# A change to a kernel

A Trainium2 kernel in Tile. Each change is traced through the code before it is run; then its result is given, and at the end why.

## The inputs

From the reference program:

~~~python
D_MODEL = 2048
BATCH = 1
SEQ = 256
DEPTH = 1
MIX_WIDTH = D_MODEL
HEAD_DIM = 128
ATTN_WIDTH = MIX_WIDTH // 2
ATTN_HEADS = ATTN_WIDTH // HEAD_DIM
POOL_WIDTH = MIX_WIDTH - ATTN_WIDTH
POOL_WINDOWS = (2, 4, 8, 16)
POOL_GROUPS = len(POOL_WINDOWS)
POOL_GROUP_WIDTH = POOL_WIDTH // POOL_GROUPS
IN_WIDTH = 3 * ATTN_WIDTH + POOL_WIDTH
MOBA_BLOCK = 256
MOBA_TOPK = 3
Q_CHUNK = 64
REL_BUCKETS = 32
REL_MAX_DIST = 1024
D_FF = 256 * ((8 * D_MODEL // 3 + 255) // 256)
CONV_WIDTH = 3
EPS = 1e-6
NEG = -1e30
kernel_name = 'hybrid_moba_pool_convffn'
_drawn_inputs = setup_inputs
def setup_inputs(seed: int = 0) -> dict:
    key = jax.random.key(seed)
    ks = jax.random.split(key, 16)
    f32 = jnp.float32
    nrm = lambda k, shape, s: jax.random.normal(k, shape, f32) * s
    return {
        'x': nrm(ks[0], (BATCH, SEQ, D_MODEL), 1.0),
        'attn_norm_g': 1.0 + nrm(ks[1], (DEPTH, D_MODEL), 0.02),
        'w_in': nrm(ks[2], (DEPTH, D_MODEL, IN_WIDTH), D_MODEL ** -0.5),
        'q_norm_g': 1.0 + nrm(ks[3], (DEPTH, HEAD_DIM), 0.02),
        'k_norm_g': 1.0 + nrm(ks[4], (DEPTH, HEAD_DIM), 0.02),
        'rel_bias': nrm(ks[5], (ATTN_HEADS, REL_BUCKETS), 0.5),
        'pool_w': nrm(ks[6], (DEPTH, POOL_GROUPS, POOL_GROUP_WIDTH, POOL_GROUP_WIDTH), POOL_GROUP_WIDTH ** -0.5),
        'pool_scale': 1.0 + nrm(ks[7], (DEPTH, POOL_WIDTH), 0.1),
        'w_out': nrm(ks[8], (DEPTH, MIX_WIDTH, D_MODEL), MIX_WIDTH ** -0.5),
        'ffn_norm_g': 1.0 + nrm(ks[9], (DEPTH, D_MODEL), 0.02),
        'w_up': nrm(ks[10], (DEPTH, D_MODEL, 2 * D_FF), D_MODEL ** -0.5),
        'conv_w': nrm(ks[11], (DEPTH, CONV_WIDTH, 2 * D_FF), CONV_WIDTH ** -0.5),
        'conv_b': nrm(ks[12], (DEPTH, 2 * D_FF), 0.01),
        'w_down': nrm(ks[13], (DEPTH, D_FF, D_MODEL), D_FF ** -0.5),
    }
def setup_inputs(seed=0):
    import zlib
    import numpy as np
    out = dict(_drawn_inputs(seed))
    spreads = {}
    factors = {'attn_norm_g': 4.403, 'q_norm_g': 8.0, 'k_norm_g': 8.0, 'ffn_norm_g': 4.177, 'conv_b': 8.0}
    for name, (base, spread) in spreads.items():
        noise = np.random.default_rng([zlib.crc32(name.encode()), seed]).standard_normal(out[name].shape)
        drawn = base * np.exp(spread * noise) if base else spread * noise
        out[name] = __import__('jax').numpy.asarray(drawn.astype(out[name].dtype))
    for name, factor in factors.items():
        out[name] = (out[name] * factor).astype(out[name].dtype)
    return out
~~~

## The kernel

This version passes the check below.

~~~python
from contextlib import ExitStack
import numpy as np
import concourse.bass as bass
import concourse.tile as tile
from concourse import mybir
from concourse._compat import with_exitstack
F32 = mybir.dt.float32
F32R = mybir.dt.float32r
AF = mybir.ActivationFunctionType
OP = mybir.AluOpType
AX = mybir.AxisListType
P = 128
D = 2048
S = 256
NT = S // P
HD = 128
NH = 8
KT = D // P
DFF = 5632
NF = DFF // P
WINDOWS = (2, 4, 8, 16)
EPS = 1e-6
NEG = -1e30
L = 384
CH = 2048
HALF = CH // 2
AHEAD = 5
FROM = 36
AFTER_DOWN = (97, 145)
RAWS = 4
C_FFN, C_PS, C_QG, C_KG, C_CW, C_CB = 0, 16, 24, 25, 26, 26 + 3 * 2 * NF
NPAR = C_CB + 2 * NF
OK = (0, 4, 12, 8)
WOFF = ((32, 32), (16, 36))
THIRDS = ((0, 8), (8, 16), (16, 22))
SEVEN = 2 * (2 * ((1, 2, 3, 4, 5, 6, 7),),) + (((0, 1, 2, 3, 4), (0, 1, 2, 3)),)
EARLY = (16, 27, 37, 38, 40, 42, 44)
PLACES = ((2, 2.5, 3, 3.5, 4, 4.5, 5, 6, 6.5), (0, 0.5, 1, 1.5, 2, 2.5, 3, 4, 4.5, 5, 6, 6.5), (0, 0.5, 1, 1.5, 2, 2.5, 3, 3.5, 4))
def out_order(blocks, pools):
    a, b, *rest = blocks
    return [a[0], a[1], pools[0], b[0], pools[1], b[1], *a[2:], *b[2:]] + [h for c in rest for h in c]
def down_order(size, sevens):
    return [*sevens, *(j for j in range(size) if j not in sevens)]
def plan():
    rows = [(k, i) for i, k in enumerate(24 * ["tok"] + 25 * ["feat"])]
    makes, t = list(EARLY), 0
    for (g0, g1), sevens, places in zip(THIRDS, SEVEN, PLACES):
        c = rows[-1][1] + 1
        makes += [len(rows) + 4 * int(p) + (5 if p % 1 else 2) for p in places]
        rows += [("feat", c + i) for i in range(4 * (g1 - g0))]
        c = rows[-1][1] + 1
        for nb in range(2):
            for i, j in enumerate(down_order(g1 - g0, sevens[nb])):
                seven = j in sevens[nb]
                if seven:
                    rows.append(("sum", t))
                    t += 1
                rows.append(("rest" if seven else "tok", c + nb * (g1 - g0) + i))
    assert len(makes) == t, (len(makes), t)
    return rows, makes
def bucket(n):
    if n < 16:
        return n
    k = 0
    while n ** 16 >= 16 ** 16 * 64 ** (k + 1):
        k += 1
    return min(16 + k, 31)
@with_exitstack
def layer(ctx: ExitStack, tc: tile.TileContext, xT, wts, mix, par, rel_d, ident_d, icnt_d, out):
    nc = tc.nc
    ctx.enter_context(tc.manual_schedule())
    keep = ctx.enter_context(tc.tile_pool(name="keep", bufs=1))
    wpool = ctx.enter_context(tc.tile_pool(name="wpool", bufs=3))
    mm = ctx.enter_context(tc.tile_pool(name="mm", bufs=2, space=bass.MemoryType.PSUM))
    sm = ctx.enter_context(tc.tile_pool(name="sm", bufs=2, space=bass.MemoryType.PSUM))
    dram = ctx.enter_context(tc.tile_pool(name="dram", bufs=1, space=bass.MemoryType.DRAM))
    ectx = ExitStack()
    early = ectx.enter_context(tc.tile_pool(name="early", bufs=1))
    def acc(name):
        return mm.tile([P, 2, 512], F32, name=name, tag="acc")
    def aux(name):
        return mm.tile([P, 512], F32, name=name, tag="aux", bufs=2)
    def small(name):
        return sm.tile([P, 512], F32, name=name, tag="small")
    pv = keep.tile([P, NPAR], F32, name="pv")
    def col(c):
        return pv[:, c:c + 1]
    raws, wparts = {}, {}
    rows, makes = plan()
    mixed = [dram.tile([P, CH], F32, name=f"mixed{i}", tag=f"mixed{i}") for i in range(len(makes))]
    order = [r for c in range(len(rows)) for r in [c] + [("make", i) for i, m in enumerate(makes) if m == c]][4:]
    def width(c):
        return 1536 if rows[c][0] == "rest" else CH
    late, free, place = {}, [f"raw{i}" for i in range(RAWS)], {}
    def raw_tile(c):
        tag = place[c] = free.pop(0)
        pool = wpool if tag != f"raw{RAWS}" else late["pool"]
        return pool.tile([P, CH], F32, name="raw", tag=tag, bufs=1)
    def load(c, lo=0, n=None, queue=None):
        if c not in raws:
            raws[c] = raw_tile(c)
        if isinstance(c, tuple):
            src, n = mix[c[1]], CH
        else:
            kind, i = rows[c]
            src, n = (mixed if kind == "sum" else wts)[i], n or width(c)
        s = slice(lo, lo + n)
        (queue or nc.sync).dma_start(raws[c][:, s], src[:, s])
    def split_piece(c, lo, n):
        if c not in wparts:
            wparts[c] = high_tile(c), low_tile(c)
        wh, wl = (w[:, lo:lo + n] for w in wparts[c])
        w = raws[c][:, lo:lo + n]
        nc.scalar.activation(wh, w, AF.Copy)
        nc.vector.tensor_tensor(wl, w, wh.bitcast(F32), op=OP.subtract)
    def high_tile(c):
        o = WOFF[rows[c][0] == "feat"][0]
        return wpool.tile([P, CH + 64], F32R, name="wh", tag="wh", bufs=4)[:, o:o + CH]
    def low_tile(c):
        o = WOFF[rows[c][0] == "feat"][1]
        return wpool.tile([P, CH + 64], F32R, name="wl", tag="wl")[:, o:o + CH]
    def split_half(u):
        split_piece(u // 2, (u % 2) * HALF, HALF)
        if u % 2:
            release(u // 2)
    def split(c):
        split_piece(c, 0, CH)
        release(c)
    def high(c):
        wparts[c] = w, = (high_tile(c)[:, :width(c)],)
        nc.scalar.activation(w, raws[c][:, :width(c)], AF.Copy)
    def low(c):
        wh, = wparts[c]
        wl = low_tile(c)[:, :width(c)]
        nc.vector.tensor_tensor(wl, raws[c][:, :width(c)], wh.bitcast(F32), op=OP.subtract)
        wparts[c] = wh, wl
        release(c)
    def make(i):
        r = raws.pop(("make", i))
        t3, t2, t4 = (r[:, k * 512:(k + 1) * 512] for k in (0, 2, 3))
        nc.vector.tensor_tensor(r[:, :1024], r[:, :1024], r[:, 512:1536], op=OP.add)
        nc.vector.tensor_tensor(t2, t3, t2, op=OP.add)
        nc.vector.tensor_tensor(t4, t2, t4, op=OP.add)
        nc.sync.dma_start(mixed[i], r)
        later(2, lambda: refill(("make", i)))
    def half(u):
        c, k = where[u]
        parts = wparts.pop(c) if k else wparts[c]
        return tuple(w[:, k * HALF:(k + 1) * HALF] for w in parts)
    def release(c):
        raws.pop(c)
        refill(c)
    def refill(c):
        free.append(place.pop(c))
        load_next()
    def load_next():
        if order:
            c = order.pop(0)
            if not isinstance(c, tuple) and c < KT // 2:
                load_xT(2 * c, 2 * c + 2)
            load(c)
    def val_half(u, ps):
        ks = (u,) if u < KT - 2 else (KT - 2, KT - 1)
        parts = [half(k) for k in ks] if u < KT - 1 else st.pop("val")
        if u == KT - 2:
            st["val"] = parts
        if u == 0:
            (wh, wl), = parts
            for lo, n in FIRST:
                b, ws = lo // 512, slice(lo, lo + n)
                for a, w in ((0, wh), (1, wh), (0, wl)):
                    for t in range(NT):
                        nc.tensor.matmul(ps[b][:, t, lo % 512:lo % 512 + n], xh[:, 0, a, t * P:(t + 1) * P], w[:, ws],
                                         start=(a == 0 and w is wh and lo % 512 == 0), stop=False,
                                         skip_group_check=True)
            return
        for b in (0, 1) if u < KT - 2 else (u - KT + 2,):
            for k, (wh, wl) in zip(ks, parts):
                for t in range(NT):
                    ws, ts = slice(b * 512, (b + 1) * 512), slice(t * P, (t + 1) * P)
                    for n, (a, w) in enumerate(((0, wh), (0, wl), (1, wh))):
                        nc.tensor.matmul(ps[b][:, t, :], xh[:, k, a, ts], w[:, ws], start=False,
                                         stop=(k == KT - 1 and n == 2), skip_group_check=True)
    def tok_half(u, act, k0, ps, first, last):
        wh, wl = half(u)
        for k in range(2):
            for t in range(NT):
                ws, ts = slice(k * 512, (k + 1) * 512), slice(t * P, (t + 1) * P)
                for n, (a, w) in enumerate(((0, wh), (0, wl), (1, wh))):
                    nc.tensor.matmul(ps[:, t, :], act[:, k0 + k, a, ts], w[:, ws],
                                     start=(first and k == 0 and n == 0),
                                     stop=(last and k == 1 and n == 2))
    def feat_mm(ps, wh, wl, act, ks, first, last):
        for n, (ws, k) in enumerate(ks):
            if first == "apart" and n == 0:
                for a in range(2):
                    nc.tensor.matmul(ps[:, a * S:(a + 1) * S], wh[:, ws], act[:, k, a, :],
                                     start=(a == 0), stop=False, skip_group_check=True)
            else:
                nc.tensor.matmul(ps, wh[:, ws], act[:, k, :, :],
                                 start=(bool(first) and n == 0), stop=False, skip_group_check=True)
            nc.tensor.matmul(ps[:, S:], wl[:, ws], act[:, k, 0, :], start=False,
                             stop=(last and n == len(ks) - 1), skip_group_check=True)
    def feat_sum(ps, wh, wl, act, ks, first, last):
        for n, (ws, k) in enumerate(ks):
            for i, (w, a) in enumerate(((wh, 0), (wh, 1), (wl, 0))):
                nc.tensor.matmul(ps, w[:, ws], act[:, k, a, :], start=(first and n == 0 and i == 0),
                                 stop=(last and n == len(ks) - 1 and i == 2))
    def feat_half(u, act, k0, ps, first, last, mm=feat_mm):
        wh, wl = half(u)
        for m in range(2):
            mm(ps[m], wh, wl, act,
               [(slice(k * 256 + m * P, k * 256 + (m + 1) * P), k0 + k) for k in range(4)],
               "apart" if first and m == 0 and rows[where[u][0]][1] in AFTER_DOWN else first, last)
    xh = keep.tile([P, KT, 2, S], F32R, name="xh", tag="h")
    xboth = keep.tile([P, KT + 2 * KT * S], F32, name="xboth", tag="c")
    xin = xboth[:, KT:KT + KT * S].rearrange("p (k t) -> p k t", t=S)
    xsq = xboth[:, KT + KT * S:].rearrange("p (a n) -> p a n", a=4)
    ident = keep.tile([P, P], F32, name="ident")
    ones = keep.tile([P, P], F32, name="ones")
    def load_xT(k0, k1, queue=None):
        c = slice(KT + k0 * S if k0 else 0, KT + k1 * S)
        (queue or nc.sync).dma_start(xboth[:, c], xT[:, c])
    def x_split(k0, k1):
        for k in range(k0, k1):
            g = xboth[:, k:k + 1]
            nc.scalar.activation(xh[:, k, 0, :], xin[:, k, :], AF.Copy, scale=g)
            nc.vector.scalar_tensor_tensor(xh[:, k, 1, :], xin[:, k, :], g,
                                           xh[:, k, 0, :].bitcast(F32), op0=OP.mult, op1=OP.subtract)
    nc.vector.memset(ones, 1.0)
    PAD = 16
    rel = early.tile([NH, 32], F32, name="rel")
    rsb = early.tile([NH, L], F32, name="rsb", tag="e", bufs=3)
    icnt = early.tile([P, 4, 16], F32, name="icnt")
    v = early.tile([P, NT, NH * HD], F32, name="v")
    pa = [early.tile([P, 2, PAD + S], F32, name=f"pa{i}") for i in range(3)]
    for t_ in pa:
        nc.gpsimd.memset(t_[:, :, :PAD], 0.0)
    nc.gpsimd.memset(rsb, NEG)
    ps = small("ps_start")
    for _ in range(8):
        nc.tensor.matmul(ps[:, :P], ones, ones, start=True, stop=True)
    def x_first():
        hi, lo = xh[:, 0, 0, :], xh[:, 0, 1, :]
        nc.vector.tensor_scalar(hi, xin[:, 0, :], xboth[:, :1], None, op0=OP.mult)
        nc.vector.scalar_tensor_tensor(lo, xin[:, 0, :], xboth[:, :1], hi.bitcast(F32), op0=OP.mult, op1=OP.subtract)
    FIRST = ((0, 256), (256, 256), (512, 512))
    nc.scalar.preload_act_table_set("natural_log_exp_and_others")
    load_xT(0, 1)
    for lo, n in FIRST:
        load(0, lo, n)
    load_xT(1, 2, nc.gpsimd)
    load(0, HALF, 512, nc.gpsimd)
    load(0, HALF + 512, 512)
    for k in (2, 3):
        load_xT(k, k + 1)
        load(1, (k % 2) * HALF, HALF)
    load_xT(4, 6)
    load(2, 0, HALF)
    load(2, HALF, HALF)
    load_xT(6, 8)
    load(3)
    x_first()
    for lo, n in FIRST:
        split_piece(0, lo, n)
    x_split(1, 2)
    split_piece(0, HALF, 512)
    split_piece(0, HALF + 512, 512)
    release(0)
    x_split(2, 3)
    split_piece(1, 0, 512)
    split_piece(1, 512, 512)
    for k in range(3, AHEAD):
        x_split(k, k + 1)
        split_half(k)
    band = dram.tile([NH, 32, L], F32, name="band")
    def load_consts():
        nc.sync.dma_start(pv, par)
        nc.sync.dma_start(rel, rel_d)
        nc.sync.dma_start(ident, ident_d)
    def load_late():
        nc.sync.dma_start(icnt, icnt_d)
    def bias_rows():
        nc.gpsimd.tensor_copy(rsb[:, S - 16:S], rel[:, 16:])
        ns = [bucket(n) for n in range(S)]
        for b in range(16, ns[-1] + 1):
            n0 = ns.index(b)
            n1 = n0 + ns.count(b)
            nc.gpsimd.tensor_copy(rsb[:, S - n1:S - n0], rel[:, 31 - b:32 - b].to_broadcast([NH, n1 - n0]))
        nc.gpsimd.dma_start(band, rsb[:, None, :].to_broadcast([NH, 32, L]))
    def bias_tile(h0, queue):
        t = early.tile([P, 4, S], F32, name="T", tag="T")
        for q in range(0, P, 32):
            src = bass.AP(tensor=band.tensor, offset=band.offset + h0 * 32 * L + P - 1 - q,
                          ap=[[L - 1, 32], [32 * L, 4], [1, S]])
            queue.dma_start(t[q:q + 32], src)
        return t
    def rsqrt(dst, t, n, pool, tag):
        s, r = tag if isinstance(tag, tuple) else (pool.tile([P, n], F32, name="rs" + i, tag=tag + i)
                                                   for i in ("_s", "_r"))
        nc.scalar.activation(s, t, AF.Ln)
        nc.scalar.activation(r, s, AF.Exp, scale=-0.5)
        nc.vector.tensor_tensor(s, r, r, op=OP.mult)
        nc.vector.scalar_tensor_tensor(s, s, -0.5, t, op0=OP.mult, op1=OP.mult)
        nc.vector.scalar_tensor_tensor(dst, s, 1.5, r, op0=OP.add, op1=OP.mult)
    def mean_sq(dst, ps):
        nc.vector.tensor_scalar(dst, ps, 1.0 / D, EPS, op0=OP.mult, op1=OP.add)
    def row_scale(dst, sq, pool):
        ps = small("ps_row")
        nc.tensor.matmul(ps[:, :S], ones, sq, start=True, stop=True)
        t = pool.tile([P, S], F32, name="trow", tag="trow")
        mean_sq(t, ps[:, :S])
        rsqrt(dst, t, S, pool, "w")
        return t
    st = {}
    qs = keep.tile([P, 1], F32, name="qs")
    e1 = keep.tile([P, NT], F32, name="e1")
    rrow = keep.tile([P, S], F32, name="rrow", tag="rrow")
    def square(a):
        nc.scalar.activation(xsq[:, a, :], xin[:, 4 * a:4 * a + 4, :], AF.Square)
    def add_squares(a, b, n):
        nc.vector.tensor_tensor(xsq[:, a, :n], xsq[:, a, :n], b, op=OP.add)
    def stats1():
        sq = xsq[:, 0, :S]
        t1 = early.tile([P, NT], F32, name="t1")
        trow = row_scale(rrow, sq, early)
        for t in range(NT):
            nc.vector.tensor_tensor_reduce(sq[:, t * P:(t + 1) * P], trow[:, t * P:(t + 1) * P], ident, 1.0, 0.0,
                                           op0=OP.mult, op1=OP.add, accum_out=t1[:, t:t + 1])
        nc.vector.tensor_scalar(e1, t1, EPS, None, op0=OP.mult)
        nc.vector.scalar_tensor_tensor(qs, col(C_QG), HD ** -0.5, col(C_KG), op0=OP.mult, op1=OP.mult)
    def v_evac(ps, b):
        nc.scalar.activation(v[:, :, b * 512:(b + 1) * 512], ps, AF.Copy)
    def raw_heads(ps, name):
        n = early.tile([P, NT * 4, HD], F32, name=name + "n", tag="hn", bufs=3)
        nc.scalar.activation(n, ps.rearrange("p t (h d) -> p (t h) d", d=HD), AF.Copy)
        return n
    def head_norm(n, name):
        sq = early.tile([P, NT * 4, HD], F32, name="sq", tag="sq")
        nc.scalar.activation(sq, n, AF.Square)
        m = early.tile([P, NT * 4], F32, name="m", tag="m")
        nc.vector.tensor_reduce(m, sq, axis=AX.X, op=OP.add)
        for t in range(NT):
            nc.vector.tensor_scalar(m[:, t * 4:t * 4 + 4], m[:, t * 4:t * 4 + 4], 1.0 / HD,
                                    e1[:, t:t + 1], op0=OP.mult, op1=OP.add)
        r = early.tile([P, NT * 4], F32, name="hr", tag="hr")
        rsqrt(r, m, NT * 4, early, "h")
        nc.vector.tensor_tensor(n, n, r[:, :, None].to_broadcast([P, NT * 4, HD]), op=OP.mult)
        return turn(n.rearrange("p n d -> p (n d)"), name, NT * 4)
    def turn(src, name, n):
        x = early.tile([P, 4, n, 32], F32, name=name + "x", tag="hn" if n == 8 else "ex", bufs=3 if n == 8 else 2)
        nc.vector.transpose(x.rearrange("p j n b -> p n j b"), src.rearrange("p (n j b) -> p n j b", j=4, b=32))
        return x, dram.tile([P, 4 * n * 32], F32, name=name + "d", tag=name + "d")
    def store(xd, queue):
        x, d = xd
        queue.dma_start(d, x.rearrange("p j n b -> p (j n b)"))
    def land(dst, xd, n, queue):
        d = xd[1]
        for j in range(4):
            src = bass.AP(tensor=d.tensor, offset=d.offset + j * n * 32,
                          ap=[[4 * n * 32, 32], [32 * 4 * n * 32, 4], [1, n * 32]])
            queue.dma_start(dst[32 * j:32 * j + 32].rearrange("a i n b -> a i (n b)"), src)
    def head_T(d, name, tag):
        dst = early.tile([P, 4, NT * 4, 32], F32, name=name, tag=tag, bufs=3 if tag == "hn" else 1)
        land(dst, d, NT * 4, nc.gpsimd if tag == "hn" else nc.sync)
        return dst
    def gains(b):
        q = early.tile([P, NT * 4, 4, 32], F32, name="qT", tag="qT")
        nc.scalar.activation(q, st["qT", b].rearrange("p i n b -> p n i b"), AF.Copy, scale=qs)
        st["qT", b] = q.rearrange("p n i b -> p n (i b)")
    hst = {}
    HALVES = ((0, slice(0, P)), (1, slice(P, L)))
    def scores(h, qT, kT, T):
        j = h % 4
        ps = small("ps_s")
        for t, s in HALVES:
            nc.tensor.matmul(ps[:, s], qT[:, 4 * t + j, :], kT[:, :, j:4 * t + j + 1:4, :].rearrange("p i t b -> p t i b"),
                             start=(t == 0), stop=True, skip_group_check=True)
        e = early.tile([P, L], F32, name="e", tag="e", bufs=3)
        mx = early.tile([P, 4], F32, name="mx", tag="mx", bufs=3)
        for t, s in HALVES:
            nc.vector.tensor_tensor_reduce(e[:, s], ps[:, s], T[:, j, (1 - t) * P:], 1.0, NEG, op0=OP.add, op1=OP.max,
                                           accum_out=mx[:, t:t + 1])
        nc.vector.tensor_scalar(mx[:, :2], mx[:, :2], -1.0, None, op0=OP.mult)
        hst[h] = e, mx
        def exps():
            for t, s in HALVES:
                nc.scalar.activation(e[:, s], e[:, s], AF.Exp, bias=mx[:, t:t + 1], accum_out=mx[:, 2 + t:3 + t])
        deferred.append(exps)
    def normalise(h):
        e, mx = hst[h]
        nc.vector.reciprocal(mx[:, 2:4], mx[:, 2:4])
        for t, s in HALVES:
            nc.vector.scalar_tensor_tensor(e[:, s], e[:, s], mx[:, 2 + t:3 + t], rrow[:, :(t + 1) * P],
                                           op0=OP.mult, op1=OP.mult)
    def probs_turn(h):
        hst[h] = turn(hst[h][0], f"e{h}", 3)
    def probs_T(h):
        d = hst[h]
        eT = early.tile([P, 4, 3, 32], F32, name="eT", tag="eT", bufs=3)
        land(eT, d, 3, nc.gpsimd)
        hst[h] = eT
    def head_out(h):
        eT = hst.pop(h)
        ps = aux("ps_av")
        hs = slice(h * HD, (h + 1) * HD)
        nc.tensor.matmul(ps[:, :S], v[:, 0, hs], eT[:, :, :2, :].rearrange("p i c b -> p c i b"),
                         start=True, stop=False, skip_group_check=True)
        nc.tensor.matmul(ps[:, P:S], v[:, 1, hs], eT[:, :, 2, :], start=False, stop=True, skip_group_check=True)
        if "cat" not in st:
            st["cat"] = keep.tile([P, KT, 2, S], F32R, name="cat", tag="c")
        cat = st["cat"]
        nc.scalar.activation(cat[:, h, 0, :], ps[:, :S], AF.Copy)
        nc.vector.tensor_tensor(cat[:, h, 1, :], ps[:, :S], cat[:, h, 0, :].bitcast(F32), op=OP.subtract)
    def add_halves(dst, ps):
        nc.scalar.activation(dst, ps[:, :, S:], AF.Copy)
        while pending:
            pending.pop(0)()
        nc.vector.tensor_tensor(dst, ps[:, :, :S], dst, op=OP.add)
    def pool_window(ps, g):
        s = early.tile([P, 2, S], F32, name="pst", tag=("sq", "hn")[g % 2], bufs=(1, 3)[g % 2])
        add_halves(s, ps)
        nc.vector.tensor_tensor(pa[0][:, :, PAD:], s, rrow[:, None, :].to_broadcast([P, 2, S]), op=OP.mult)
        st["win", g] = s
    def window_sums(g, d, n):
        for _ in range(n):
            if d == WINDOWS[g]:
                return
            i = d.bit_length()
            cur, nxt = pa[0 if d == 1 else 1 + i % 2], pa[1 + (i + 1) % 2]
            nc.vector.tensor_tensor(nxt[:, :, PAD:], cur[:, :, PAD:], cur[:, :, PAD - d:PAD + S - d], op=OP.add)
            d *= 2
    def window_mean(g):
        s = st["win", g]
        cur = pa[1 + WINDOWS[g].bit_length() % 2]
        w = WINDOWS[g]
        nc.vector.tensor_tensor(cur[:, :, PAD:PAD + w], cur[:, :, PAD:PAD + w],
                                icnt[:, g:g + 1, :w].to_broadcast([P, 2, w]), op=OP.mult)
        nc.vector.scalar_tensor_tensor(s, cur[:, :, PAD:], 1.0 / w, pa[0][:, :, PAD:], op0=OP.mult, op1=OP.subtract)
    def pool_mixed(g):
        s = st.pop(("win", g))
        c = slice(8 + 2 * g, 10 + 2 * g)
        nc.scalar.activation(st["cat"][:, c, 0, :], s, AF.Copy)
        nc.vector.tensor_tensor(st["cat"][:, c, 1, :], s, st["cat"][:, c, 0, :].bitcast(F32), op=OP.subtract)
    def pool_half(u, g0):
        wh, wl = half(u)
        cat = st["cat"]
        for i in range(2):
            g = g0 - i
            ps = [(small if i else aux)("ps_pool")[:, :S] for m in range(2)]
            for m in range(2):
                feat_sum(ps[m], wh, wl, cat,
                         [(slice((2 * i + k) * 256 + m * P, (2 * i + k) * 256 + (m + 1) * P), 8 + 2 * g + k)
                          for k in range(2)], True, True)
            st["pool", i] = ps
        for i in range(2):
            g, ps = g0 - i, st.pop(("pool", i))
            parts = [(8 + 2 * g + m, ps[m], col(C_PS + 2 * g + m)) for m in range(2)]
            for k, src, gc in parts:
                nc.scalar.activation(cat[:, k, 0, :], src, AF.Copy, scale=gc)
            for k, src, gc in parts:
                nc.vector.scalar_tensor_tensor(cat[:, k, 1, :], src, gc, cat[:, k, 0, :].bitcast(F32),
                                               op0=OP.mult, op1=OP.subtract)
    steps, hooks, pre, deferred = [], [], {}, []
    hold, splits, now, agenda, firsts, pending = set(), [], [0], {}, {}, []
    where = []
    def later(n, f):
        agenda.setdefault(now[0] + n, []).append(f)
    def tok_block(post):
        box = {}
        for i in range(8):
            def run(u, i=i):
                if i == 0:
                    box["ps"] = acc("ps_tok")
                tok_half(u, xh, 2 * i, box["ps"], i == 0, i == 7)
                if i == 7:
                    post(box["ps"])
            steps.append([run])
    def feat_block(act, ks, post, final=False):
        box, runs = {}, []
        for i, k0 in enumerate(ks):
            def run(u, i=i, k0=k0):
                if i == 0:
                    box["acc"] = None if final else acc("ps_feat")
                    box["ps"] = [small("ps_feat")[:, :S] if final else box["acc"][:, m, :] for m in range(2)]
                feat_half(u, act(), k0, box["ps"], i == 0, i == len(ks) - 1, feat_sum if final else feat_mm)
                if i == len(ks) - 1:
                    post(box["ps"] if final else box["acc"])
            runs.append([run])
        return runs
    def after(u, f):
        hooks.append((u, f))
    XK = (0, 4, 8, 12)
    box_v = []
    for k in range(KT):
        def run(u):
            if u == 0:
                box_v.extend(acc("ps_val") for _ in range(2))
            val_half(u, box_v)
            if u >= KT - 2:
                nm = "kq"[u - KT + 2]
                st[nm, 0] = raw_heads(box_v[u - KT + 2], nm + "0")
        steps.append([run])
    for nm in "kq":
        tok_block(lambda ps, nm=nm: st.__setitem__((nm, 1), raw_heads(ps, nm + "1")))
    for b in range(2):
        tok_block(lambda ps, b=b: v_evac(ps, b))
    for g in (3, 2, 1, 0):
        steps += feat_block(lambda: xh, XK, lambda ps, g=g: pool_window(ps, g))
        e = len(steps)
        if g:
            after(e, lambda g=g: window_sums(g, 1, 2))
            after(e + 1, lambda g=g: (window_sums(g, 4, 2), window_mean(g)))
            after(e + 2, lambda g=g: pool_mixed(g))
        else:
            after(e, lambda g=g: (window_sums(g, 1, 1), window_mean(g)))
            after(e + 1, lambda g=g: deferred.append(lambda: pool_mixed(g)))
    for u in range(AHEAD, 8):
        pre[u - AHEAD] = lambda u=u: x_split(u, u + 1)
    for k in range(8, KT, 2):
        pre[k - 4] = lambda k=k: x_split(k, k + 2)
    for a in range(4):
        after(3 * a + 3, lambda a=a: square(a))
    after(7, lambda: add_squares(0, xsq[:, 1, :], 4 * S))
    after(13, lambda: add_squares(2, xsq[:, 3, :], 4 * S))
    after(14, lambda: add_squares(0, xsq[:, 2, :], 4 * S))
    after(15, lambda: (add_squares(0, xsq[:, 0, 2 * S:], 2 * S), add_squares(0, xsq[:, 0, S:2 * S], S)))
    after(2, load_consts)
    after(17, stats1)
    after(15, load_late)
    after(17, bias_rows)
    after(23, lambda: st.__setitem__(("T", 0), bias_tile(0, nc.gpsimd)))
    for b in range(2):
        for nm, u0, u1 in (("k", (19, 26)[b], (23, 41)[b]), ("q", (22, 36)[b], (26, 39)[b])):
            after(u0, lambda nm=nm, b=b: (st.__setitem__((nm, b), head_norm(st[nm, b], f"{nm}{b}")),
                                          store(st[nm, b], nc.gpsimd)))
            after(u1, lambda nm=nm, b=b: st.__setitem__(
                (nm + "T", b), head_T(st[nm, b], nm + "T", "kT" if nm == "k" else "hn")))
        after((31, 47)[b], lambda b=b: gains(b))
        for j in range(4):
            h = 4 * b + j
            u, ul, uo = ((32, 35, 40), (40, 44, 48), (48, 52, 55), (55, 59, 63))[h // 2]
            after(uo, lambda h=h: head_out(h))
            after(u, lambda h=h, b=b: scores(h, st["qT", b], st["kT", b], st["T", b]))
            after(u + 1, lambda h=h: (normalise(h), probs_turn(h), store(hst[h], nc.gpsimd)))
            after(ul, lambda h=h: probs_T(h))
        if b == 0:
            after(41, lambda: st.__setitem__(("T", 1), bias_tile(4, nc.sync)))
    def open_late():
        ectx.close()
        pool = ctx.enter_context(tc.tile_pool(name="late", bufs=1))
        late["pool"] = pool
        late["prow"] = pool.tile([P, 8], F32, name="prow", tag="prow")
        late["qrow"] = pool.tile([32, 3, 8], F32, name="qrow", tag="qrow")
        late["x2f"] = [block("x2f").rearrange("p (k t) -> p k t", t=S) for _ in range(4)]
        for k0, k1 in ((0, 2), (2, 4), (4, 8), (8, 12), (12, KT)):
            nc.sync.dma_start(x2_tiles(k0, k1), xT[:, KT + k0 * S:KT + k1 * S].rearrange("p (k t) -> p k t", t=S))
        late["sq"] = pool.tile([P, 2, S], F32, name="sq2", tag="y1")
        new_u()
        free.append(f"raw{RAWS}")
        load_next()
    def new_u():
        late["u"] = late["pool"].tile([P, 2, 2 + S], F32, name="u", tag="u")
        nc.gpsimd.memset(late["u"][:, :, :2], 0.0)
    def x2_tiles(k0, k1):
        return late["x2f"][k0 // 4][:, k0 % 4:k0 % 4 + k1 - k0, :]
    def scratch(name):
        return late["pool"].tile([P, 2, S], F32, name=name, tag="fs", bufs=2)
    def block(name, dt=F32):
        return late["pool"].tile([P, 1024], dt, name=name, tag="sums", bufs=6)
    def residual(ps, g):
        x2, s = x2_tiles(2 * g, 2 * g + 2), scratch("fs")
        add_halves(s, ps)
        nc.vector.tensor_tensor(x2, s, x2, op=OP.add)
        if g == 0:
            nc.scalar.activation(late["sq"], x2, AF.Square)
            return
        s = late["pool"].tile([P, 2, S], F32, name="xs", tag="y0")
        nc.scalar.activation(s, x2, AF.Square)
        nc.vector.tensor_tensor(late["sq"], late["sq"], s, op=OP.add)
    def x2_split(g):
        if "h" not in late:
            late["h"] = keep.tile([P, KT, 2, S], F32R, name="x2h", tag="h")
        x2, dst = x2_tiles(2 * g, 2 * g + 2), late["h"]
        for i in range(2):
            nc.scalar.activation(dst[:, 2 * g + i, 0, :], x2[:, i, :], AF.Copy, scale=col(C_FFN + 2 * g + i))
        for i in range(2):
            nc.vector.scalar_tensor_tensor(dst[:, 2 * g + i, 1, :], x2[:, i, :], col(C_FFN + 2 * g + i),
                                           dst[:, 2 * g + i, 0, :].bitcast(F32), op0=OP.mult, op1=OP.subtract)
    def x2_turn(q):
        if q == 0:
            late["x2"] = late["pool"].tile([P, NT, D], F32, name="x2")
        x = block("x2x").rearrange("p (n j b) -> p n j b", n=8, j=4)
        nc.vector.transpose(x.rearrange("p n j b -> p j n b"),
                            x2_tiles(4 * q, 4 * q + 4).rearrange("p j (n b) -> p j n b", b=32))
        d = dram.tile([P, 1024], F32, name="x2d", tag="x2d", bufs=2)
        nc.gpsimd.dma_start(d, x.rearrange("p n j b -> p (n j b)"))
        for i in range(4):
            for t in range(NT):
                dst = late["x2"][32 * i:32 * i + 32, t, q * 512:(q + 1) * 512]
                nc.gpsimd.dma_start(dst.rearrange("c (j f) -> c j f", j=4),
                                    bass.AP(tensor=d.tensor, offset=d.offset + t * 512 + i * 128,
                                            ap=[[1024, 32], [32 * 1024, 4], [1, 128]]))
    def sums2():
        sq, pool = late["sq"], late["pool"]
        x, r, q = sq[:, 1, :], late["prow"], late["qrow"]
        nc.vector.transpose(x, sq[:, 0, :])
        nc.vector.tensor_reduce(r, x.rearrange("p (j b) -> p j b", b=32), axis=AX.X, op=OP.add)
        for i in range(3):
            nc.vector.tensor_copy(q[:, i, :], r[32 * i + 32:32 * i + 64])
        nc.vector.tensor_tensor(q[:, 0, :], q[:, 0, :], q[:, 1, :], op=OP.add)
        nc.vector.tensor_tensor(q[:, 2, :], q[:, 2, :], r[:32], op=OP.add)
        nc.vector.tensor_tensor(q[:, 0, :], q[:, 0, :], q[:, 2, :], op=OP.add)
        d = dram.tile([32, 8], F32, name="row_d", tag="row_d")
        nc.gpsimd.dma_start(d, q[:, 0, :])
        late["row"] = pool.tile([P, 2, S], F32, name="row", tag="y0")[:, 0, :]
        nc.gpsimd.dma_start(late["row"], bass.AP(tensor=d.tensor, offset=d.offset, ap=[[0, P], [1, S]]))
    def stats2():
        late["rrow"] = keep.tile([P, S], F32, name="rrow2", tag="rrow")
        a, b = scratch("rs0"), scratch("rs1")
        t = a[:, 0, :]
        mean_sq(t.rearrange("p (j a) -> p a j", a=32), late["row"].rearrange("p (a j) -> p a j", j=8))
        rsqrt(late["rrow"], t, S, late["pool"], (a[:, 1, :], b[:, 0, :]))
    o0 = len(steps)
    outs = []
    for g in range(D // 256):
        def post(ps, g=g):
            residual(ps, g)
            if g == D // 256 - 1:
                sq = late["sq"]
                nc.vector.tensor_tensor(sq[:, 0, :], sq[:, 0, :], sq[:, 1, :], op=OP.add)
                sums2()
                x2_split(g)
        outs.append(feat_block(lambda: st["cat"], OK, post))
    pools = [[lambda u, g=g: pool_half(u, g)] for g in (3, 1)]
    steps += out_order(outs, pools)
    for g in range(D // 256 - 1):
        after(steps.index(outs[g][-1]) + (3 if g == 0 else 1), lambda g=g: x2_split(g))
    after(o0 + 4, open_late)
    def conv_in(ps):
        s = scratch("fs")
        add_halves(s, ps)
        nc.vector.tensor_tensor(late["u"][:, :, 2:], s, late["rrow"][:, None, :].to_broadcast([P, 2, S]), op=OP.mult)
    def conv(f0_, which, apart=None):
        u = late["u"]
        y = late["pool"].tile([P, 2, S], F32, name="y", tag=f"y{which}")
        z = [scratch("z") for _ in range(2)]
        def half_of(m):
            f = f0_ + m
            cw = [col(C_CW + i * 2 * NF + f) for i in range(3)]
            nc.scalar.activation(y[:, m, :], u[:, m, 2:], AF.Identity, scale=cw[2], bias=col(C_CB + f))
            for i in range(2):
                nc.scalar.activation(z[i][:, m, :], u[:, m, 1 - i:1 - i + S], AF.Copy, scale=cw[1 - i])
        half_of(0)
        later(apart, lambda: half_of(1)) if apart else half_of(1)
        return y, z
    def taps(y, z):
        for t in z:
            nc.vector.tensor_tensor(y, y, t, op=OP.add)
        return y
    def gate(ps, g):
        if g == 0:
            stats2()
        elif any(g == g0 for g0, _ in THIRDS):
            new_u()
        conv_in(ps)
        def rest(parts):
            y = late["gate"] = taps(*parts)
            pending.append(lambda: nc.scalar.activation(y, y, AF.Silu))
            if any(g + 1 == g1 for _, g1 in THIRDS):
                pending.pop()()
        def start():
            parts = conv(2 * g, 0)
            later(2, lambda: rest(parts))
        deferred.append(start)
    def value(ps, g, j, seven, end, late_sums):
        conv_in(ps)
        def join(y):
            if j == 0:
                late["hid"] = keep.tile([P, KT, 2, S], F32R, name="hid", tag="c")
            hid, ks = late["hid"], slice(2 * j, 2 * j + 2)
            nc.vector.tensor_tensor(y, y, late["gate"], op=OP.mult)
            high_part = lambda: nc.scalar.activation(hid[:, ks, 0, :], y, AF.Copy)
            later(1, high_part) if end else pending.append(high_part)
            later(2, lambda: rest2(y, hid, ks))
        def rest(parts):
            y = taps(*parts)
            later(1, lambda: join(y)) if end else join(y)
        def start():
            parts = conv(NF + 2 * g, 1, 1 if end else None)
            later(3 if end else 2, lambda: rest(parts))
        deferred.append(start)
        def rest2(y, hid, ks):
            nc.vector.tensor_tensor(hid[:, ks, 1, :], y, hid[:, ks, 0, :].bitcast(F32), op=OP.subtract)
            if seven and end:
                later(1, lambda: left_sums(y, j, 1, 2))
            elif seven:
                left_sums(y, j, *((2, 2) if late_sums else (None, None)))
    def left_sums(y, j, n_high, n_low):
        s = y.rearrange("p a (b n) -> p (a b) n", n=P)
        if j == 7:
            pair = [late["pool"].tile([P, n], F32R, name="sums7", tag=tag)[:, :512] for n, tag in ((516, "u"), (512, "y0"))]
        else:
            parts = block("sums", F32R)
            pair = [parts[:, :512], parts[:, 512:]]
        late["S", j] = pair = [t.rearrange("p (b n) -> p b n", n=P) for t in pair]
        for out_, a, b, op in ((3, 3, 1, OP.subtract), (1, 0, 1, OP.subtract), (0, 3, 0, OP.add), (2, 2, 0, OP.subtract)):
            nc.vector.tensor_tensor(s[:, out_, :], s[:, a, :], s[:, b, :], op=op)
        high_part = lambda: nc.scalar.activation(pair[0], s, AF.Copy)
        low_part = lambda: nc.vector.tensor_tensor(pair[1], s, pair[0].bitcast(F32), op=OP.subtract)
        if n_high:
            later(n_high, high_part)
            later(n_low, low_part)
        else:
            pending.append(high_part)
            firsts.setdefault(now[0] + 4, []).append(low_part)
    def product(ps, left, right, first, last):
        (ah, al), (wh, wl) = left, right
        for n, (a, w) in enumerate(((ah, wh), (ah, wl), (al, wh))):
            nc.tensor.matmul(ps, a, w, start=(first and n == 0), stop=(last and n == 2), skip_group_check=True)
    def quarters(c):
        return [tuple(w[:, i * 512:(i + 1) * 512] for w in wparts[c]) for i in range(wparts[c][0].shape[1] // 512)]
    def seven_mixed(u, j, run, first):
        c = where[u][0]
        t3, t1, t2, t4 = quarters(c)
        del wparts[c]
        s2, s3, _, s1 = (tuple(t[:, i, :] for t in late["S", j]) for i in range(4))
        a22 = tuple(late["hid"][:, 2 * j + 1, a, P:] for a in range(2))
        p1, p5, p6, p7 = run["p"]
        product(p6, s2, t2, first, False)
        product(p7, s3, t3, first, False)
        product(run["c"][1][0], a22, t4, (1, 0) in run["left"], False)
        product(p5, s1, t1, first, False)
    def seven_rest(u, j, run, first, last):
        c = where[u][0]
        b11, b22, b21 = quarters(c)
        del wparts[c]
        a11, a12 = (tuple(late["hid"][:, 2 * j + k, a, :P] for a in range(2)) for k in range(2))
        s4 = tuple(t[:, 2, :] for t in late["S", j])
        c0 = run["c"][0]
        product(run["p"][0], a11, b11, first, last)
        product(c0[0], a12, b21, (0, 0) in run["left"], False)
        product(c0[1], s4, b22, (0, 1) in run["left"], False)
        run["left"] &= {(1, 1)}
        if last:
            a = scratch("sa").rearrange("p a n -> p (a n)")
            nc.scalar.activation(a, run["p"][0], AF.Copy)
            deferred.append(lambda: seven_sums(run, a))
    def seven_sums(run, a):
        x2, c = late["x2"], run["x2"]
        _, p5, p6, p7 = run.pop("p")
        adds = [lambda: nc.vector.tensor_tensor(c(0, 0), a, c(0, 0), op=OP.add),
                lambda: nc.vector.tensor_tensor(c(0, 1), c(0, 1), b, op=OP.subtract),
                lambda: nc.vector.tensor_tensor(c(1, 0), d, c(1, 0), op=OP.add),
                lambda: nc.vector.tensor_tensor(c(1, 1), c(1, 1), d, op=OP.subtract)]
        if run["n"]:
            b = scratch("sb")
        else:
            b = late["pool"].tile([P, 2, S], F32, name="sb", tag="y1")
        b = b.rearrange("p a n -> p (a n)")
        nc.vector.tensor_tensor(b, a, p6, op=OP.subtract)
        if run["n"]:
            adds.pop(0)()
        d = scratch("sd").rearrange("p a n -> p (a n)")
        nc.vector.tensor_tensor(d, b, p7, op=OP.add)
        second = x2[:, :, run["n"] + 512:run["n"] + 1024]
        nc.vector.tensor_tensor(second, second, p5[:, None, :].to_broadcast([P, 2, 512]), op=OP.subtract)
        for i, f in enumerate(adds):
            f() if run["end"] else later((2 if run["n"] else 4) + 2 * min(i, 2), f)
    def eight_products(u, j, run, fresh, last, final):
        hid = late["hid"]
        parts = [half(u), half(u + 1)]
        for t in range(NT):
            for b in range(2):
                cuts, c = [(run["c"][t][b], 0, 512, (t, b) in fresh)], run["c"][t][b]
                if final and t and b:
                    cuts = [(c[:, :256], 0, 256, (t, b) in fresh), (run["spare"][:, :256], 256, 256, True)]
                for ps, lo, m, new in cuts:
                    w = slice(b * 512 + lo, b * 512 + lo + m)
                    for i, (wh, wl) in enumerate(parts):
                        act = tuple(hid[:, 2 * j + i, a, t * P:(t + 1) * P] for a in range(2))
                        product(ps, act, (wh[:, w], wl[:, w]), new and i == 0, last and i == 1)
                    if final and t and not lo:
                        run["done"](t, b * 512, 512)
                    if lo:
                        x2 = late["x2"][:, t, run["n"] + 768:run["n"] + 1024]
                        nc.vector.tensor_tensor(x2, ps, x2, op=OP.add)
                        nc.sync.dma_start(out[:, t, run["n"] + 768:run["n"] + 1024], x2)
            if last and not (final and t):
                run["done"](t, 0, 1024)
            while splits:
                splits.pop()()
    for n, ((g0, g1), sevens) in enumerate(zip(THIRDS, SEVEN)):
        ups = []
        for g in range(g0, g1):
            ups.append(feat_block(lambda: late["h"], XK, lambda ps, g=g: gate(ps, g)))
            ups.append(feat_block(lambda: late["h"], XK,
                                  lambda ps, g=g, j=g - g0, sevens=sevens, left=g1 - 1 - g: value(ps, g, j, any(j in s for s in sevens), left == 0, left == 1)))
        u0 = len(steps)
        steps += [h for b in ups for h in b]
        if n == 0:
            for q in range(4):
                after(u0 + 2 + 3 * q, lambda q=q: x2_turn(q))
        for nb in range(2):
            run = {"n": nb * 1024, "end": n == 2 and nb == 1}
            def done(t, lo, m, run=run, n=n, nb=nb):
                x2 = late["x2"][:, t, run["n"] + lo:run["n"] + lo + m]
                c = run["c"][t]
                if m == 1024:
                    parts = [(c[b], x2[:, b * 512:(b + 1) * 512]) for b in range(2)]
                else:
                    parts = [(c[lo // 512], x2)]
                for b, (ps, x) in enumerate(parts):
                    add = lambda ps=ps, x=x: nc.vector.tensor_tensor(x, ps, x, op=OP.add)
                    later(3, add) if not nb and t and b else add()
                if n == 2:
                    k = min(m, 768 - lo) if nb and t else m
                    store = lambda: nc.sync.dma_start(out[:, t, run["n"] + lo:run["n"] + lo + k], x2[:, :k])
                    store() if nb else later(9, store)
            run["done"] = done
            run["x2"] = lambda t, b, run=run: late["x2"][:, t, run["n"] + b * 512:run["n"] + (b + 1) * 512]
            fresh0 = {(t, b) for t in range(NT) for b in range(2)}
            js = down_order(g1 - g0, sevens[nb])
            for j in js:
                def chunk(u, j=j, nb=nb, run=run, sevens=sevens[nb], js=js, fresh0=fresh0, end=n == 2 and nb == 1):
                    if j == js[0]:
                        run["left"] = set(fresh0)
                        pair = [acc("ps_down") for _ in range(2)]
                        ones_ = [[f("ps_down") for f in (aux, small)] for _ in range(2)]
                        twos = [[t[:, b, :] for b in range(2)] for t in pair]
                        if nb:
                            (p6, p7), (p5, p1), (c10, c00), (c01, c11) = twos + ones_
                            run["c"] = [[c00, c01], [c10, c11]]
                        else:
                            run["c"], ((p6, p7), (p5, p1)) = ones_, twos
                        run["p"] = p1, p5, p6, p7
                        run["spare"] = twos[0][0]
                    if j in sevens:
                        seven_mixed(u, j, run, j == sevens[0])
                    else:
                        eight_products(u, j, run, run["left"], j == js[-1], end and j == js[-1])
                        run["left"] = set()
                if j == js[-1]:
                    hold.add(len(steps))
                steps.append([chunk])
                steps.append([lambda u, j=j, run=run, sevens=sevens[nb]: j in sevens and
                              seven_rest(u, j, run, j == sevens[0], j == sevens[-1])])
    for u, f in hooks:
        steps[u].append(f)
    n = len(steps)
    assert n == 2 * wts.shape[0], (n, wts.shape)
    starts = {}
    for c, (kind, i) in enumerate(rows):
        for k in range(1 if kind in ("sum", "rest") else 2):
            where.append((c, k))
        starts[len(where) - k - 1] = c
    assert n == len(where), (n, len(where))
    for u in range(n):
        if u in pre:
            pre[u]()
        if u + AHEAD < 8:
            split_half(u + AHEAD)
        elif u in starts:
            c, now[0] = starts[u] + 2, u
            for f in firsts.pop(u, ()):
                f()
            if c < FROM:
                split(c)
            if FROM - 1 <= c < len(rows) - 1:
                high(c + 1)
            if FROM <= c < len(rows):
                splits.append(lambda c=c: low(c))
                if u not in hold:
                    splits.pop()()
            for i, m in enumerate(makes):
                if m == c:
                    make(i)
            for f in agenda.pop(u, ()):
                f()
        while deferred:
            deferred.pop(0)()
        steps[u][0](u)
        for f in steps[u][1:]:
            f()
def turned(a):
    return a.reshape(-1, 4, 4, 4, 32).transpose(0, 1, 3, 2, 4).reshape(-1, D)
def chunks(w_in, pool_w, w_out, w_up, w_down):
    def tok(w, c0):
        return [w[k:k + 256, c0:c0 + 512].reshape(2, P, 512).transpose(1, 0, 2).reshape(P, HALF)
                for k in range(0, D, 256)]
    mix = []
    def pair(w, k, c0, seven):
        b11, b12, b21, b22 = (w[(k + i) * P:(k + i + 1) * P, c0 + j * 512:c0 + (j + 1) * 512]
                              for i in range(2) for j in range(2))
        if seven:
            mix.append(np.concatenate([b22, b12, b11, b21], axis=1))
            return [np.concatenate([b11, b22], axis=1), np.concatenate([b21, np.zeros_like(b21)], axis=1)]
        return [np.concatenate([b11, b12], axis=1), np.concatenate([b21, b22], axis=1)]
    def feat(w, c0, ks):
        return [w[k * P:(k + 4) * P, c0:c0 + 256].reshape(4, P, 256).transpose(1, 0, 2).reshape(P, HALF) for k in ks]
    XK = (0, 4, 8, 12)
    out = [np.concatenate([w_in[k:k + P, 1024:1536], w_in[k:k + P, :512]], axis=1) for k in range(0, D, P)]
    for c0 in (1536, 512, 2048, 2560):
        out += tok(w_in, c0)
    pw = feat(pool_w[::-1].reshape(4 * 256, 256), 0, (0, 4))
    for g in (3, 2, 1, 0):
        out += feat(w_in, 3072 + 256 * g, XK)
    out += out_order([feat(w_out, 256 * g, OK) for g in range(D // 256)], pw)
    w_down = turned(w_down)
    for (g0, g1), sevens in zip(THIRDS, SEVEN):
        for g in range(g0, g1):
            out += feat(w_up, 256 * g, XK) + feat(w_up, DFF + 256 * g, XK)
        for nb in range(2):
            for j in down_order(g1 - g0, sevens[nb]):
                out += pair(w_down, 2 * (g0 + j), 1024 * nb, j in sevens[nb])
    return np.stack([np.concatenate(out[i:i + 2], axis=1) for i in range(0, len(out), 2)]), np.stack(mix)
def kernel(x, attn_norm_g, w_in, q_norm_g, k_norm_g, rel_bias, pool_w, pool_scale,
           w_out, ffn_norm_g, w_up, conv_w, conv_b, w_down):
    import concourse.bacc as bacc
    from concourse.bass_utils import run_bass_kernel_spmd
    x, w_in, pool_w, w_out, w_up, w_down = (np.asarray(a)[0] for a in (x, w_in, pool_w, w_out, w_up, w_down))
    def cols(a):
        a = np.asarray(a)[0]
        return a.reshape(-1, P).T
    par = np.concatenate([cols(ffn_norm_g), cols(pool_scale), cols(q_norm_g),
                          cols(k_norm_g), cols(conv_w), cols(conv_b)], axis=1)
    icnt = np.ones((P, 4, 16), np.float32)
    for g, w in enumerate(WINDOWS):
        icnt[:, g, :w] = np.float32(w) / (np.arange(w) + 1).astype(np.float32)
    wts, mix = chunks(w_in, pool_w, w_out, w_up, w_down)
    arrays = {
        "xT": np.concatenate([cols(attn_norm_g), x.T.reshape(KT, P, S).transpose(1, 0, 2).reshape(P, KT * S)], axis=1),
        "wts": wts,
        "mix": mix,
        "par": par,
        "rel": np.asarray(rel_bias)[:, ::-1],
        "ident": np.eye(P, dtype=np.float32),
        "icnt": icnt,
    }
    arrays = {f"in_{k}": np.ascontiguousarray(a) for k, a in arrays.items()}
    nc = bacc.Bacc("TRN2", target_bir_lowering=False, num_devices=1, dynamic_dma_scratch_size=8192)
    args = [nc.dram_tensor(k, a.shape, mybir.dt.from_np(a.dtype), kind="ExternalInput").ap()
            for k, a in arrays.items()]
    out = nc.dram_tensor("out", (P, NT, D), F32, kind="ExternalOutput").ap()
    with tile.TileContext(nc) as tc:
        layer(tc, *args, out)
    r = run_bass_kernel_spmd(nc, [arrays], core_ids=[0])
    return np.ascontiguousarray(turned(r.results[0]["out"].transpose(1, 0, 2))).reshape(1, S, D)
~~~

## The check

Each version is built for the chip and then run in the instruction-level simulator with its race detector on. The run must end, and the outputs must be finite and agree with the reference within bounds. A version can fail by a data race, a semaphore race, a deadlock, NaN or inf, wrong values, a read of memory that it has not written, or a refusal by the build. The simulator fills memory that was never written with NaN and refuses most reads of bytes that still belong to an earlier tile. Tile gives a tile its slot at its first write; tiles of one tag take their slots in the order in which the code first writes them, while other ready work may be reordered; a deadlock over slots is found when the kernel is built. The race detector takes semaphore waits and drains, with what follows from them, as order. Queue order serves between TensorE's matmuls and transposes, except in the row-tile case below; on another engine it does not order a compute instruction's write after an earlier compute instruction's read, whatever the distance. It also counts as data races, when nothing orders them, two engines on one PSUM bank and 32-partition quadrant, reads included; two matmuls from different row tiles of one tiling mode into one bank and quadrant; and two Pool instructions in which different Q7 cores both read or both write the same 16 partitions, the cores being counted from each operand's start partition. A wait on an engine's compute instruction covers its earlier compute instructions. Most reads of SBUF or PSUM bytes last written under another tensor's name are refused, padding included.

## Change 1, to the kernel above

~~~diff
--- before.py
+++ after.py
@@ -33,9 +33,9 @@
 OK = (0, 4, 12, 8)
 WOFF = ((32, 32), (16, 36))
 THIRDS = ((0, 8), (8, 16), (16, 22))
-SEVEN = 2 * (2 * ((1, 2, 3, 4, 5, 6, 7),),) + (((0, 1, 2, 3, 4), (0, 1, 2, 3)),)
+SEVEN = 2 * (2 * ((1, 2, 3, 4, 5, 6, 7),),) + (2 * ((0, 1, 2, 3, 4),),)
 EARLY = (16, 27, 37, 38, 40, 42, 44)
-PLACES = ((2, 2.5, 3, 3.5, 4, 4.5, 5, 6, 6.5), (0, 0.5, 1, 1.5, 2, 2.5, 3, 4, 4.5, 5, 6, 6.5), (0, 0.5, 1, 1.5, 2, 2.5, 3, 3.5, 4))
+PLACES = ((2, 2.5, 3, 3.5, 4, 4.5, 5, 6, 6.5), (0, 0.5, 1, 1.5, 2, 2.5, 3, 4, 4.5, 5, 6, 6.5), (0, 0.5, 1, 1.5, 2, 2.5, 3, 3.5, 4, 4.5))
 def out_order(blocks, pools):
     a, b, *rest = blocks
     return [a[0], a[1], pools[0], b[0], pools[1], b[1], *a[2:], *b[2:]] + [h for c in rest for h in c]
@@ -749,10 +749,11 @@
     def seven_sums(run, a):
         x2, c = late["x2"], run["x2"]
         _, p5, p6, p7 = run.pop("p")
-        adds = [lambda: nc.vector.tensor_tensor(c(0, 0), a, c(0, 0), op=OP.add),
-                lambda: nc.vector.tensor_tensor(c(0, 1), c(0, 1), b, op=OP.subtract),
-                lambda: nc.vector.tensor_tensor(c(1, 0), d, c(1, 0), op=OP.add),
-                lambda: nc.vector.tensor_tensor(c(1, 1), c(1, 1), d, op=OP.subtract)]
+        engine = nc.gpsimd if run["end"] else nc.vector
+        adds = [lambda: engine.tensor_tensor(c(0, 0), a, c(0, 0), op=OP.add),
+                lambda: engine.tensor_tensor(c(0, 1), c(0, 1), b, op=OP.subtract),
+                lambda: engine.tensor_tensor(c(1, 0), d, c(1, 0), op=OP.add),
+                lambda: engine.tensor_tensor(c(1, 1), c(1, 1), d, op=OP.subtract)]
         if run["n"]:
             b = scratch("sb")
         else:
~~~

### Trace

1. Hunks in order.
   - `SEVEN`: in the last third (n = 2, size 6), the nb = 1 run takes sevens (0,1,2,3,4) instead of (0,1,2,3). This touches `rows`, `makes`, `mix`, `wts`, the `mixed` DRAM tiles, the step list, the PSUM groups of that run and `late["S", 4]`.
   - `PLACES`: one extra make at 4.5 in the last third.
   - `seven_sums`: the four adds go to `nc.gpsimd` when `run["end"]`. They touch `late["x2"]` and the "fs" scratches a, b and d.

2. Do the counts agree? Old sums: 7+7+7+7+5+4 = 37; old makes: 7 `EARLY` + 9 + 12 + 9 = 37. New sums: 38; new makes: 7+9+12+10 = 38, so `assert len(makes) == t` holds. On the host, `pair` appends to `mix` by the same `sevens` test, giving 38 blocks in the same order. For j = 4, rows change from one "tok" (two entries in `where`) to "sum" and "rest" (one each). Steps per j stay at two, so `n == 2 * wts.shape[0]` and `n == len(where)` both hold.

3. Is the new make placed legally? Place 4.5 gives len(rows) + 16 + 5, offset 21 of the 24 feat rows. It runs at the step of row offset 19, after make 4 at offset 18. The spacing 14, 17, 18, 21 resembles earlier pairs such as 10, 13, 14. `later(2, ...)` is met at a row start, because feat rows hold two steps each. The sum row for nb = 1, j = 4 is loaded far later, and its DRAM read of `mixed[37]` follows `nc.sync.dma_start(mixed[i], r)`, an order Tile tracks. This closes.

4. Is `late["S", 4]` available in the second run? `value` computes `seven` with `any(j in s for s in sevens)`, and j = 4 was already seven in nb = 0, so the sums exist. The tag "sums" has 6 slots and nothing is allocated there afterwards, so the longer life blocks nobody.

5. Are the Pool adds legal? a, b, d and `c(t, b)` are F32 SBUF views, [P, 512]; no operand is in PSUM. The Trainium skill's PSUM page says GpSimd cannot touch PSUM, and the PSUM reads (p6, p7, p5) stay on `nc.vector`. The GPSIMD page treats `tensor_tensor` add as an ordinary operation.

6. Does moving them break order? With n = 1024, b = a − p6 runs on the vector engine, then `adds.pop(0)()` reads a on Pool, then d is written by the vector engine. "fs" has two slots, so d takes a's slot, and its first write must wait for the Pool read. Tile tracks that reader, and it is emitted earlier, so there is no cycle. The `second` subtraction on the vector engine precedes the Pool updates of c(0,1) and c(1,1); each is a tracked dependence through x2. All Pool operands start at partition 0, so the cores map alike. Nothing fails here.

7. Next, the PSUM groups of the nb = 1 run. `down_order(6, (0,1,2,3,4))` is [0,1,2,3,4,5]. At j = 0, `run["left"]` holds all four (t, b). The unpacking gives p6, p7, p5, p1 from the two acc tiles, and c10, c00 = aux0, small0; c01, c11 = aux1, small1. `run["spare"]` is `twos[0][0]`, the bank of p6.

8. Which banks do the sevens write? `seven_mixed` writes p6, p7, `run["c"][1][0]` and p5. `seven_rest` writes p1, c0[0] and c0[1]. None writes `run["c"][1][1]`. After the first rest, `run["left"] &= {(1, 1)}` leaves {(1,1)}, and it stays so through j = 4.

9. First eight-product step: formerly j = 4 with `final` false. Its cut for (1,1) was `(run["c"][t][b], 0, 512, True)`, filling all 512 columns of c11; then j = 5 was final. Now j = 5 is both the first and the last eight, with `final` = True and fresh = {(1,1)}.

10. Run j = 5 by hand.
    - t = 0: both banks accumulate at full width and `done(0, 0, 1024)` is called.
    - t = 1, b = 0: full width, then `done(1, 0, 512)`.
    - t = 1, b = 1: `cuts = [(c[:, :256], 0, 256, ...), (run["spare"][:, :256], 256, 256, True)]`. The first cut writes only columns 0–255 of c11. The second half of the product goes to the spare bank.

11. Is c11 then read only in its first half? After the lo = 0 cut, `run["done"](t, b * 512, 512)` runs with m = 512, so `parts = [(c[lo // 512], x2)]`, which is the whole c11 view and x2 of width 512. Since nb = 1, `add()` is issued at once: `nc.vector.tensor_tensor(x, ps, x, op=OP.add)` over 512 columns. The limit `k = min(m, 768 - lo)` = 256 narrows only the store, not the add. Columns 256–511 of c11 were never written under this tile in this run.

12. Could another write fill them? `start` clears the accumulation bits and no data; the Trainium skill's PSUM page says bytes that the matmul does not write keep their old contents. The tile is a new `small("ps_down")`, so those bytes date from an earlier tile of tag "small" (the previous run's `ps_down`, or older), under another tile's name. In the passing code, j = 4 filled them and the full-width add was right. Here nothing does.

13. Does the spare bank add trouble? p6 is read by `seven_sums`, emitted through `deferred` before the eight step; the matmul into the spare waits for that tracked reader. `new` is True, so it starts cleanly.

14. Weighing. Counts, makes, Pool operands and scratch order all hold. The full-width add over c11, half of which was never written, is certain on every schedule. The simulator should refuse that read as bytes of an earlier tile before the wrong sums in x2 columns 1792–2047 of t = 1 could be compared. The forecast is a refused read.

Verdict before the run: it reads memory that it has not written, or goes out of bounds (chance of passing: 4 in 100).

### Result

The version read memory that it had not written, or went out of bounds.

~~~text
RuntimeError: Attempt to read data for psum tensor ps_down_8420 (id: 124) accessed memory that's potentially conflicting with
  - ps_down_8201 (line 84, id: 118)
~~~

## Trying a fix

Steps 10 to 12 found this: ps_down_8420 is likely c11, whose columns 256 to 511 stay unwritten; ps_down_8201, made at line 84 by small, left its bytes there. The add must stop where the first cut stops, so done needs the cut's width.

~~~diff
--- before.py
+++ after.py
@@ -783,5 +783,5 @@
                         product(ps, act, (wh[:, w], wl[:, w]), new and i == 0, last and i == 1)
                     if final and t and not lo:
-                        run["done"](t, b * 512, 512)
+                        run["done"](t, b * 512, m)
                     if lo:
                         x2 = late["x2"][:, t, run["n"] + 768:run["n"] + 1024]
@@ -811,5 +811,5 @@
                     parts = [(c[b], x2[:, b * 512:(b + 1) * 512]) for b in range(2)]
                 else:
-                    parts = [(c[lo // 512], x2)]
+                    parts = [(c[lo // 512][:, :m], x2)]
                 for b, (ps, x) in enumerate(parts):
                     add = lambda ps=ps, x=x: nc.vector.tensor_tensor(x, ps, x, op=OP.add)
~~~

For t = 1, b = 1 the add now takes 256 columns of c11 into x2 columns 1536 to 1791, and the spare add covers 1792 to 2047. The store width stays 256, and b = 0 keeps 512. No tile or count changes. The remaining risk is a fault hidden behind the refused read: the Pool adds or the fifth seven-product block giving a race or wrong values. Their dependences are tracked, so passing is likely. Chance of passing: 91 in 100.

The patched version passed the check.

The pass confirms that cutting both the width and the PSUM view closes the refused read, and that the Pool adds and the fifth seven-product block hold under the check; the patched version was not run on a chip. It cures the fault and keeps the whole change. It gives up one case: if an earlier eight-product step had filled c11, passing `m` would drop that step's columns 256 to 511.

## Why change 1 failed

The rule comes from the stated check: most reads of SBUF or PSUM bytes last written under another tensor's name are refused, as this add's was. Before the change, the j = 4 eight-product step filled c11 at full width, so the add of 512 columns in `done` was sound although the last step diverted half of its product for that bank.

A chip would be harmed (not run). The Trainium skill's PSUM page says a starting matmul clears bits, not data, so stale sums would enter x2 columns 1792 to 2047 of t = 1, which are then stored.

The trace in hindsight. The trace's forecast was right. Steps 9 to 12 decided it. One false detail, in step 3: "after make 4 at offset 18". With `c = starts[u] + 2` and `m == c`, the make placed at 18 runs at row offset 16, just as the new one, placed at 21, runs at 19; the order is unaffected. The counts of 37 and 38 and columns 1792 to 2047 recount correctly. The result confirms step 14's earlier-tile refusal. The Pool adds of steps 5 and 6 stay in the patched version, which passed; that settles them for the simulator only.

To carry over. When a change reassigns which steps write an accumulator, check whether the final step, especially one that diverts part of its output to a spare bank, relied on an earlier step to fill the columns that the evacuation reads.
